# Recurrence roots of the last tile, softmax denominators, and layer-1 scheduling around the third query pair and the gate slabs

A Trainium2 kernel in raw Bass, reviewed for correctness before it was run.

## The reference

~~~python
import jax
import jax.numpy as jnp
from jax import lax
import numpy as np
D_MODEL = 1024
BATCH = 1
SEQ = 256
DEPTH = 2
GRID_W = 64
CTX_LEN = 256
EPS = 1e-6
NEG_INF = -1e30
D_A = 1024
K_A = 3
N_HEADS = 8
N_KV = 2
HEAD_DIM = 128
GROUP = N_HEADS // N_KV
Q_W = N_HEADS * HEAD_DIM
KV_W = N_KV * HEAD_DIM
WINDOW = 128
BLOCK = 128
ROPE_THETA = 10000.0
D_C = 1024
K_C = 4
LRU_BLOCKS = 8
LRU_BS = D_C // LRU_BLOCKS
LRU_C = 8.0
D_D = 1024
K_D = 31
N_BRANCH = 4
D_FF = -(-8 * D_MODEL // (3 * 256)) * 256
SPLIT_SIZES = (D_A, D_A, D_A, Q_W, KV_W, KV_W, D_C, D_C, D_D, D_D, N_BRANCH * D_MODEL)
N_IN = 3 * D_A + Q_W + 2 * KV_W + 2 * D_C + 2 * D_D + N_BRANCH * D_MODEL
kernel_name = 'hybrid_parallel_dit_block'
def _rmsnorm(x, g):
    x32 = x.astype(jnp.float32)
    y = x32 * lax.rsqrt(jnp.mean(jnp.square(x32), axis=-1, keepdims=True) + EPS)
    return (y * g.astype(jnp.float32)).astype(x.dtype)
def _layernorm(x, g, b):
    x32 = x.astype(jnp.float32)
    mu = jnp.mean(x32, axis=-1, keepdims=True)
    var = jnp.mean(jnp.square(x32 - mu), axis=-1, keepdims=True)
    y = (x32 - mu) * lax.rsqrt(var + EPS) * g.astype(jnp.float32) + b.astype(jnp.float32)
    return y.astype(x.dtype)
def _modulate(x, g, shift, scale):
    return _rmsnorm(x, g) * (1.0 + scale) + shift
def _dwconv(x, w):
    k = w.shape[0]
    left = k // 2
    return lax.conv_general_dilated(
        x, w[:, None, :].astype(x.dtype), window_strides=(1,),
        padding=[(left, k - 1 - left)],
        dimension_numbers=('NWC', 'WIO', 'NWC'),
        feature_group_count=x.shape[-1])
def _split_cols(p):
    cuts, acc = [], 0
    for s in SPLIT_SIZES[:-1]:
        acc += s
        cuts.append(acc)
    return jnp.split(p, cuts, axis=-1)
def _heads(t, n):
    return t.reshape(t.shape[0], t.shape[1], n, HEAD_DIM)
def _axial_rope(n_tok):
    rows = n_tok // GRID_W
    row = jnp.repeat(jnp.arange(rows), GRID_W).astype(jnp.float32)
    col = jnp.tile(jnp.arange(GRID_W), rows).astype(jnp.float32)
    half = HEAD_DIM // 2
    inv_freq = ROPE_THETA ** (-jnp.arange(0, half, 2, dtype=jnp.float32) / half)
    ang_r = row[:, None] * inv_freq[None, :]
    ang_c = col[:, None] * inv_freq[None, :]
    ang = jnp.concatenate([ang_r, ang_r, ang_c, ang_c], axis=-1)
    return jnp.cos(ang), jnp.sin(ang)
def _rotate(t, cos, sin):
    t1, t2, t3, t4 = jnp.split(t, 4, axis=-1)
    t_rot = jnp.concatenate([-t2, t1, -t4, t3], axis=-1)
    return (t * cos[:, None, :] + t_rot * sin[:, None, :]).astype(t.dtype)
def _band(t, nb):
    tb = t.reshape(t.shape[0], nb, BLOCK, t.shape[2], t.shape[3])
    tp = jnp.pad(tb, ((0, 0), (1, 1), (0, 0), (0, 0), (0, 0)))
    return jnp.concatenate([tp[:, :-2], tp[:, 1:-1], tp[:, 2:]], axis=2)
def _window_attention(q, k, v, kc, vc, sink):
    B, L = q.shape[0], q.shape[1]
    nb = L // BLOCK
    n_loc = 3 * BLOCK
    n_ctx = kc.shape[1]
    scale = HEAD_DIM ** -0.5
    qb = q.reshape(B, nb, BLOCK, N_KV, GROUP, HEAD_DIM)
    kb, vb = _band(k, nb), _band(v, nb)
    s_loc = jnp.einsum('bnqkgd,bnskd->bnkgqs', qb, kb, preferred_element_type=jnp.float32) * scale
    blk = jnp.arange(nb)[:, None]
    qpos = blk * BLOCK + jnp.arange(BLOCK)[None, :]
    kpos = (blk - 1) * BLOCK + jnp.arange(n_loc)[None, :]
    valid = ((jnp.abs(qpos[:, :, None] - kpos[:, None, :]) <= WINDOW)
             & (kpos[:, None, :] >= 0) & (kpos[:, None, :] < L))
    s_loc = jnp.where(valid[None, :, None, None], s_loc, NEG_INF)
    s_ctx = jnp.einsum('bnqkgd,bskd->bnkgqs', qb, kc, preferred_element_type=jnp.float32) * scale
    s_sink = jnp.broadcast_to(sink.astype(jnp.float32).reshape(1, 1, N_KV, GROUP, 1, 1), s_loc.shape[:-1] + (1,))
    p = jax.nn.softmax(jnp.concatenate([s_loc, s_ctx, s_sink], axis=-1), axis=-1).astype(v.dtype)
    o = (jnp.einsum('bnkgqs,bnskd->bnqkgd', p[..., :n_loc], vb)
         + jnp.einsum('bnkgqs,bskd->bnqkgd', p[..., n_loc:n_loc + n_ctx], vc))
    return o.reshape(B, L, Q_W)
def _context_attention(q, k, v, sink):
    B, Lc = q.shape[0], q.shape[1]
    qg = q.reshape(B, Lc, N_KV, GROUP, HEAD_DIM)
    s = jnp.einsum('bqkgd,bskd->bkgqs', qg, k, preferred_element_type=jnp.float32) * (HEAD_DIM ** -0.5)
    s_sink = jnp.broadcast_to(sink.astype(jnp.float32).reshape(1, N_KV, GROUP, 1, 1), s.shape[:-1] + (1,))
    p = jax.nn.softmax(jnp.concatenate([s, s_sink], axis=-1), axis=-1)[..., :Lc].astype(v.dtype)
    o = jnp.einsum('bkgqs,bskd->bqkgd', p, v)
    return o.reshape(B, Lc, Q_W)
def _linear_scan(a, b, reverse):
    def combine(e1, e2):
        a1, b1 = e1
        a2, b2 = e2
        return a1 * a2, a2 * b1 + b2
    return lax.associative_scan(combine, (a, b), axis=1, reverse=reverse)
def _rglru_gates(u, wa, ba, wx, bx, lam):
    B, L, C = u.shape
    ub = u.reshape(B, L, LRU_BLOCKS, LRU_BS)
    r = jax.nn.sigmoid(jnp.einsum('blnc,ncd->blnd', ub, wa, preferred_element_type=jnp.float32).reshape(B, L, C)
                       + ba.astype(jnp.float32))
    i = jax.nn.sigmoid(jnp.einsum('blnc,ncd->blnd', ub, wx, preferred_element_type=jnp.float32).reshape(B, L, C)
                       + bx.astype(jnp.float32))
    log_a = -LRU_C * jax.nn.softplus(-lam.astype(jnp.float32)) * r
    a = jnp.exp(log_a)
    b = jnp.sqrt(-jnp.expm1(2.0 * log_a)) * (i * u.astype(jnp.float32))
    return a, b
def _rglru_direction(uc, u, wa, ba, wx, bx, lam, reverse):
    ac, bc = _rglru_gates(uc, wa, ba, wx, bx, lam)
    _, hc = _linear_scan(ac, bc, reverse)
    h0 = hc[:, 0] if reverse else hc[:, -1]
    a, b = _rglru_gates(u, wa, ba, wx, bx, lam)
    a_cum, h = _linear_scan(a, b, reverse)
    return hc, h + a_cum * h0[:, None, :]
def _rglru_bidir(uc, u, wa, ba, wx, bx, lam):
    hc_f, h_f = _rglru_direction(uc, u, wa[0], ba[0], wx[0], bx[0], lam[0], False)
    hc_b, h_b = _rglru_direction(uc, u, wa[1], ba[1], wx[1], bx[1], lam[1], True)
    return (hc_f + hc_b).astype(u.dtype), (h_f + h_b).astype(u.dtype)
def _short_conv(b_gate, c_gate, u, w):
    return b_gate * _dwconv(c_gate * u, w)
def _conformer_conv(u_val, u_gate, w, bias, g, beta):
    z = _dwconv(u_val * jax.nn.sigmoid(u_gate), w) + bias
    return jax.nn.silu(_layernorm(z, g, beta))
def _merge(gate_logits, ys, w_out):
    B, L = gate_logits.shape[0], gate_logits.shape[1]
    g = jax.nn.sigmoid(gate_logits).reshape(B, L, N_BRANCH, D_MODEL)
    y = jnp.stack(ys, axis=2)
    return jnp.sum(g * y, axis=2) @ w_out
def _swiglu(h, w_in, w_out):
    gate, up = jnp.split(h @ w_in, 2, axis=-1)
    return (jax.nn.silu(gate) * up) @ w_out
def _mix_sublayer(h, hc, cos, sin, need_ctx, w_in, conv_a, sink, conv_c, conv_c_b, lru_wa, lru_ba,
                  lru_wx, lru_bx, lru_lam, conv_d, conv_d_b, ln_d_g, ln_d_b,
                  w_a_out, w_b_out, w_c_out, w_d_out, w_out):
    a_b, a_c, a_u, q, k, v, r_g, r_u, d_v, d_g, gl = _split_cols(h @ w_in)
    ca_b, ca_c, ca_u, cq, ck, cv, cr_g, cr_u, cd_v, cd_g, cgl = _split_cols(hc @ w_in)
    kc, vc = _heads(ck, N_KV), _heads(cv, N_KV)
    y_b = _window_attention(_rotate(_heads(q, N_HEADS), cos, sin), _rotate(_heads(k, N_KV), cos, sin),
                            _heads(v, N_KV), kc, vc, sink)
    u = _dwconv(r_u, conv_c) + conv_c_b
    uc = _dwconv(cr_u, conv_c) + conv_c_b
    rec_c, rec = _rglru_bidir(uc, u, lru_wa, lru_ba, lru_wx, lru_bx, lru_lam)
    ys = (_short_conv(a_b, a_c, a_u, conv_a) @ w_a_out,
          y_b @ w_b_out,
          (jax.nn.gelu(r_g) * rec) @ w_c_out,
          _conformer_conv(d_v, d_g, conv_d, conv_d_b, ln_d_g, ln_d_b) @ w_d_out)
    out = _merge(gl, ys, w_out)
    if not need_ctx:
        return out, None
    ys_c = (_short_conv(ca_b, ca_c, ca_u, conv_a) @ w_a_out,
            _context_attention(_heads(cq, N_HEADS), kc, vc, sink) @ w_b_out,
            (jax.nn.gelu(cr_g) * rec_c) @ w_c_out,
            _conformer_conv(cd_v, cd_g, conv_d, conv_d_b, ln_d_g, ln_d_b) @ w_d_out)
    return out, _merge(cgl, ys_c, w_out)
def setup_inputs(seed: int = 0) -> dict:
    key = jax.random.key(seed)
    ks = iter(jax.random.split(key, 40))
    f32 = jnp.float32
    def nrm(shape, scale):
        return jax.random.normal(next(ks), shape, f32) * scale
    u = jax.random.uniform(next(ks), (DEPTH, 2, D_C), f32, 0.9, 0.999)
    s = u ** (1.0 / LRU_C)
    lam = jnp.log(s) - jnp.log1p(-s)
    return {
        'x': nrm((BATCH, SEQ, D_MODEL), 1.0),
        'c': nrm((BATCH, D_MODEL), 1.0),
        'ctx': nrm((BATCH, CTX_LEN, D_MODEL), 1.0),
        'c_ctx': nrm((D_MODEL,), 1.0),
        'w_mod': nrm((DEPTH, D_MODEL, 6 * D_MODEL), 0.5 * D_MODEL ** -0.5),
        'b_mod': nrm((DEPTH, 6 * D_MODEL), 0.02),
        'g_mix': 1.0 + nrm((DEPTH, D_MODEL), 0.02),
        'w_in': nrm((DEPTH, D_MODEL, N_IN), D_MODEL ** -0.5),
        'conv_a': nrm((DEPTH, K_A, D_A), K_A ** -0.5),
        'sink': nrm((DEPTH, N_HEADS), 0.5),
        'conv_c': nrm((DEPTH, K_C, D_C), K_C ** -0.5),
        'conv_c_b': nrm((DEPTH, D_C), 0.02),
        'lru_wa': nrm((DEPTH, 2, LRU_BLOCKS, LRU_BS, LRU_BS), LRU_BS ** -0.5),
        'lru_ba': nrm((DEPTH, 2, D_C), 0.02),
        'lru_wx': nrm((DEPTH, 2, LRU_BLOCKS, LRU_BS, LRU_BS), LRU_BS ** -0.5),
        'lru_bx': nrm((DEPTH, 2, D_C), 0.02),
        'lru_lam': lam,
        'conv_d': nrm((DEPTH, K_D, D_D), K_D ** -0.5),
        'conv_d_b': nrm((DEPTH, D_D), 0.02),
        'ln_d_g': 1.0 + nrm((DEPTH, D_D), 0.02),
        'ln_d_b': nrm((DEPTH, D_D), 0.02),
        'w_a_out': nrm((DEPTH, D_A, D_MODEL), D_A ** -0.5),
        'w_b_out': nrm((DEPTH, Q_W, D_MODEL), Q_W ** -0.5),
        'w_c_out': nrm((DEPTH, D_C, D_MODEL), D_C ** -0.5),
        'w_d_out': nrm((DEPTH, D_D, D_MODEL), D_D ** -0.5),
        'w_out': nrm((DEPTH, D_MODEL, D_MODEL), D_MODEL ** -0.5),
        'g_ffn': 1.0 + nrm((DEPTH, D_MODEL), 0.02),
        'w_ffn_in': nrm((DEPTH, D_MODEL, 2 * D_FF), D_MODEL ** -0.5),
        'w_ffn_out': nrm((DEPTH, D_FF, D_MODEL), D_FF ** -0.5),
        'g_final': 1.0 + nrm((D_MODEL,), 0.02),
    }
def reference(x, c, ctx, c_ctx, w_mod, b_mod, g_mix, w_in, conv_a, sink, conv_c, conv_c_b, lru_wa, lru_ba,
              lru_wx, lru_bx, lru_lam, conv_d, conv_d_b, ln_d_g, ln_d_b, w_a_out, w_b_out, w_c_out, w_d_out,
              w_out, g_ffn, w_ffn_in, w_ffn_out, g_final):
    cos, sin = _axial_rope(x.shape[1])
    xc = ctx
    for l in range(DEPTH):
        need_ctx = l < DEPTH - 1
        m = jax.nn.silu(c) @ w_mod[l] + b_mod[l]
        mc = jax.nn.silu(c_ctx) @ w_mod[l] + b_mod[l]
        sh1, sc1, gt1, sh2, sc2, gt2 = jnp.split(m[:, None, :], 6, axis=-1)
        csh1, csc1, cgt1, csh2, csc2, cgt2 = jnp.split(mc[None, None, :], 6, axis=-1)
        o, oc = _mix_sublayer(
            _modulate(x, g_mix[l], sh1, sc1), _modulate(xc, g_mix[l], csh1, csc1), cos, sin, need_ctx,
            w_in[l], conv_a[l], sink[l], conv_c[l], conv_c_b[l], lru_wa[l], lru_ba[l], lru_wx[l], lru_bx[l],
            lru_lam[l], conv_d[l], conv_d_b[l], ln_d_g[l], ln_d_b[l], w_a_out[l], w_b_out[l], w_c_out[l],
            w_d_out[l], w_out[l])
        x = x + gt1 * o
        x = x + gt2 * _swiglu(_modulate(x, g_ffn[l], sh2, sc2), w_ffn_in[l], w_ffn_out[l])
        if need_ctx:
            xc = xc + cgt1 * oc
            xc = xc + cgt2 * _swiglu(_modulate(xc, g_ffn[l], csh2, csc2), w_ffn_in[l], w_ffn_out[l])
    return _rmsnorm(x, g_final)
_drawn_inputs = setup_inputs
def setup_inputs(seed=0):
    import zlib
    import numpy as np
    out = dict(_drawn_inputs(seed))
    spreads = {}
    factors = {'g_mix': 3.714,
     'sink': 8.0,
     'lru_ba': 48.656,
     'lru_bx': 37.798,
     'conv_d_b': 38.489,
     'ln_d_g': 64.0,
     'ln_d_b': 64.0,
     'g_ffn': 7.502,
     'g_final': 8.419,
     'conv_c_b': 3.563}
    for name, (base, spread) in spreads.items():
        noise = np.random.default_rng([zlib.crc32(name.encode()), seed]).standard_normal(out[name].shape)
        drawn = base * np.exp(spread * noise) if base else spread * noise
        out[name] = jnp.asarray(drawn.astype(out[name].dtype))
    for name, factor in factors.items():
        out[name] = (out[name] * factor).astype(out[name].dtype)
    return out
~~~

## The kernel before

This version passed the check below.

Parts that the change does not touch are left out, as marked.

~~~python
from contextlib import ExitStack
import numpy as np
import concourse.bass as bass
from concourse import mybir
P = 128
F32 = mybir.dt.float32
F32R = mybir.dt.float32r
ALU = mybir.AluOpType
ACT = mybir.ActivationFunctionType
AX = mybir.AxisListType
ds = bass.ds
DEPTH = 2
D = 1024
KC = D // P
NX = 256
NC = 256
NT = NX + NC
HEADS, KVH, HD = 8, 2, 128
SCALE = float(HD) ** -0.5
EPS = 1e-6
TAPS_A, TAPS_C, TAPS_D = 3, 4, 31
FF_TILES = 22
FF_PARTS = (8, 8, 6)
PAD = 15
SEG = NX + 2 * PAD
GW = 2 * SEG
UROW = NT + 4
SLAB = KC * 2 * P
HALF = SLAB // 2
SHORT = FF_PARTS[-1] * P
LAST_OUT = f"ff_out{len(FF_PARTS) - 1}"
NMOD = 6 * KC // 2
MOD_FIRST = 2 * KC // 2
UNIT_RUN = [("a_out", 3, 4), ("d_out", 0, 4), ("w_out", 0, 1), ("ff_in0", 0, 4), ("ff_out0", 0, 2), ("ff_in1", 0, 4),
            ("ff_out1", 0, 2), ("ff_in2", 0, 2)]
UNIT_AT = {at: w for w, at in enumerate((name, i) for name, lo, hi in UNIT_RUN for i in range(lo, hi))}
UNIT_PARTS = {("a_out", 5): [(0, 0)], ("a_out", 6): [(0, 1)], ("a_out", 7): [(1, 0)], ("d_out", 0): [(1, 1)],
# ... lines 38 to 40 left out
UNIT_BATCHES = [(0, 2), (2, 6), (6, 8), (8, 20)]
CONV_SHARES = {"c_out": (5, 5, 5, 5, 5, 5, 5, 3), "b_out": (4, 5, 5, 5, 5, 5, 5, 5), "a_cu": (4,) * 8, "a_b": (4, 4, 4, 3)}
CONV_EARLY = sum(CONV_SHARES["c_out"])
# ... lines 44 to 56 left out
POOL_WHOLE = ("c_in", "kv", "q", "d_in", "c_out", "b_out", "a_cu", "a_b", "w_out")
WARM_UP = (2, 3)
GELU_C = 0.7978845608028654
GELU_A = 0.044715
NEG = -1e30
# ... lines 62 to 67 left out
NPRM = _at
STAGES = [("c_in", 8), ("kv", 2), ("q", 4), ("d_in", 8), ("c_out", 8), ("b_out", 8), ("a_cu", 8), ("a_b", 4),
# ... lines 70 to 72 left out
LAYER_SLABS = sum(n for _, n in STAGES)
# ... lines 74 to 99 left out
ATTENTION = [[("t0", 8), ("t1", 10), ("o01", 13), ("t2", 13), ("o2", 16)],
             [("t0", 10), ("t1", 12), ("o01", 16)]]
LATE = 3
# ... lines 103 to 109 left out
def build(nc, stream, modw, lruw, xT, cT, prm, rope, consts, outT):
    with ExitStack() as ctx:
        def sb(name, n, dt=F32):
            return ctx.enter_context(nc.sbuf_tensor(name, [P, n], dt))
# ... lines 114 to 116 left out
        def sem(name):
            return ctx.enter_context(nc.semaphore(name))
        X = sb("X", KC * NT)
        HH = sb("HH", KC * UROW, F32R)
        HL = sb("HL", KC * UROW, F32R)
        ZH = sb("ZH", KC * NT, F32R)
        ZL = sb("ZL", KC * NT, F32R)
        S, SR = sb_and_rounded("S", KC * NT)
        G = sb("G", KC * GW)
        CD = sb("CD", KC * NT)
        PADA, PADR = sb_and_rounded("PADA", 2 * GW)
        RAW = sb("RAW", 2 * SLAB)
        WH = sb("WH", 2 * SLAB, F32R)
        WL = sb("WL", 2 * SLAB, F32R)
        TMP, TMPR = sb_and_rounded("TMP", 7 * NT)
        PRM = sb("PRM", DEPTH * NPRM)
        ROPE = sb("ROPE", 2 * NX)
        CST = sb("CST", 5 * P + 2)
        MOD = sb("MOD", 2 * 48)
        AMP = sb("AMP", 2 * 2 * KC)
        CIN = sb("CIN", 2 * KC)
        SILC = sb("SILC", 32 * KC + 30)
        SELB = sb("SELB", 32)
        SG = sb("SG", 2 * KC)
        LC = sb("LC", 2 * 16)
        LT = sb("LT", 5 * 16)
        EPST = sb("EPST", 2)
        WARM = sb("WARM", 1)
        BD2 = sb("BD2", KC)
        SM = sb("SM", 3 * 14)
        PS = ctx.enter_context(nc.psum_tensor("PS", [P, 8, 512], F32))
        HB = LT[:, 32:64]
        EPSC, EPS4 = EPST[:, 0:1], EPST[:, 1:2]
        IDENT, ONES, ROT = CST[:, 0:P], CST[:, P:2 * P], CST[:, 2 * P:3 * P]
        TRI = [CST[:, 3 * P:4 * P], CST[:, 4 * P:5 * P]]
        COS, SIN = ROPE[:, 0:NX], ROPE[:, NX:2 * NX]
        def tmp(i, a=0, b=NT):
            return TMP[:, i * NT + a:i * NT + b]
        KT = [tmp(0), tmp(1)]
        KH = [SR[:, t * NT:(t + 1) * NT] for t in range(2)]
        KL = [TMPR[:, t * NT:(t + 1) * NT] for t in range(2)]
        def values(at, kv, c):
            first = (at + c // 2) * NT + (c % 2) * 256 + kv * P
            return SR[:, first:first + P]
        PR = [tmp(4).rearrange("p (c t) -> p c t", c=2),
              G[:, 7 * GW:8 * GW].rearrange("p (c t) -> p c t", c=2)[:, :, PAD:PAD + NX]]
        PTH = [TMPR[:, (5 + u) * NT:(6 + u) * NT] for u in range(2)]
        PTL = [PADR[:, u * NT:(u + 1) * NT] for u in range(2)]
        QH = [SR[:, (2 + s) * NT:(3 + s) * NT] for s in range(2)]
        QL = [TMPR[:, (2 + s) * NT:(3 + s) * NT] for s in range(2)]
        MROW = [tmp(6, 0, NX), tmp(6, NX, NT)]
        ALT = [CD[:, 0:NT], tmp(2), CD[:, NT:2 * NT], tmp(3), tmp(5), tmp(6), PADA[:, 0:NT], PADA[:, NT:2 * NT]]
        KR = [CD[:, 4 * NT:5 * NT], CD[:, 5 * NT:6 * NT]]
        QR = [[S[:, (6 + t) * NT + s * NX:(6 + t) * NT + s * NX + NX] for t in range(2)] for s in range(2)]
        def lru(n, j, w=NT):
            if n == KC - 1 and j in (0, 2):
                return row(CD, KC - 2 + j // 2, w)
            return (ALT[j] if n % 2 else S[:, j * NT:(j + 1) * NT])[:, 0:w]
        def ctx_first(ap):
            return ap.rearrange("p (c t) -> p c t", c=2)[:, ::-1]
        def par(l, name, i=0, n=1):
            return PRM[:, ds(i + (l * NPRM + _cols[name]), n)] if not isinstance(i, int) else \
                PRM[:, l * NPRM + _cols[name] + i:l * NPRM + _cols[name] + i + n]
        def row(t, j, w=NT, a=0):
            return t[:, j * NT + a:j * NT + a + w] if isinstance(j, int) else t[:, ds(j * NT + a, w)]
        def urow(t, k, c, w=NX, a=0):
            at = k * UROW + c * (NX + 2) + a
            return t[:, at:at + w]
        def ushift(t, c):
            return t[:, 0:KC * UROW].rearrange("p (k n) -> p k n", n=UROW)[:, :, c * (NX + 2) + NX:(c + 1) * (NX + 2)]
        def shift_of(c):
            return MOD[:, c * 48 + 24:c * 48 + 24 + KC].unsqueeze(2).broadcast_to([P, KC, 2])
        def ubank(t, c, w=NX, a=0):
            return PS[:, ((4, 6), (5, 1))[t][c], a:a + w]
        def scratch(nm, k, c, c_all):
            if nm == "n1":
                return bank(2 + 2 * (k % 2) + c, NX)
            if c_all == 1:
# ... lines 195 to 209 left out
        MOD_HOMES = [S[:, 0:SLAB], S[:, SLAB:2 * SLAB], CD[:, 0:SLAB], CD[:, SLAB:2 * SLAB],
                     RAW[:, SLAB:2 * SLAB], TMP[:, 2 * NT:6 * NT], G[:, 0:SLAB], G[:, SLAB:2 * SLAB]]
        MOD_ORDER = [j + h * (MOD_FIRST // 2) for j in range(MOD_FIRST // 2) for h in range(2)]
        UNIT_HOMES = [G[:, 0:2 * SLAB], CD[:, 0:2 * SLAB]]
        ACROSS = tmp(5)
        SQUARES = [PADA[:, 0:NT], PADA[:, NT:2 * NT], tmp(0), tmp(1), ROPE[:, :]]
# ... lines 216 to 232 left out
        def stage_sems(l):
            a = {}
            def st(name, names=""):
                a[name] = Steps(sem(f"{name}_{l}"), names)
            def both(name, names, turns):
# ... lines 238 to 267 left out
            both("ab_a", "z0 z1", KC // 2)
            st("ab_v", "p0 l0 l1" if l else "e0 e1 p0 p1 l0")
            for nm in ("co", "ao", "do"):
                both(f"{nm}_a", "sg", KC)
            st("bo_a", "sg")
            both("ao_v", "t", KC)
            both("do_v", "t", KC)
            st("bo_v", "s")
            again("kv_a", "c0 sw v0 v1 x0 x1 h0 h1")
            again("kv_v", "a0 a1 b0 s0 b1 s1 vl l0 l1")
            st("q_a", "sw x0 x1" if l == 0 else "sw")
            st("q_v", "a0 b0 s0 b1 s1")
            ctx_unit = l == 0
            st("di_qs")
            both("di_ql", "q", KC)
            st("di_l", "p0 p1 p2" if ctx_unit else "p0 p1")
            st("di_a", "p0 e0 p1 e1 t0 " + ("p2a p2 e2 " if ctx_unit else "") + "t1 " + ("t2 " if ctx_unit else "") + "th")
            both("di_z", "z", KC)
            st("di_v", "k0 m0 s0 n0 f0 k1 m1 s1 n1 f1 d0 r0 q0 d1 r1 q1 " + ("m2 s2 n2 f2 d2 r2 q2a q2" if ctx_unit else ""))
            st("di_s", " ".join(f"s{u}" for u in range(2 + ctx_unit)))
            st("di_p", " ".join(x for x, _ in ATTENTION[l] if x[0] in "to"))
            tiles = range(KC)
            again("ln_v", " ".join([f"a{k}" for k in tiles[1:]] + ["mu"] + [f"c{k}" for k in tiles] + [f"v{k}" for k in tiles[1:]]
                                + ["rstd", "n0"]
                                + [f"n{k} s{k - 1}" for k in tiles if k > 0] + [f"s{KC - 1}"]))
            again("ln_a", " ".join([f"q{k}" for k in tiles] + ["rms"] + [f"g{k}" for k in tiles]))
            again("ln_p", "mean var")
            st("ln_h")
            st("ln_l")
            st("pad_v")
            st("ws_a")
            st("ws_v")
            for nm in ("wo", "fo"):
                st(f"{nm}_v", "x0")
            for f in range(len(FF_PARTS)):
                both(f"fi{f}_a", "sg zh", FF_PARTS[f])
                both(f"fi{f}_v", "p z", FF_PARTS[f])
            return a
        L = []
# ... lines 307 to 316 left out
        def out_of(e, l, stage, n):
            e.wait_ge(slab_out[n % 2], pair_base(l, stage) + n // 2 + 2)
        def swap_home(l, n):
            return 6 if l and n == 3 else 6 + n % 2
        def head_query(l, n):
# ... lines 322 to 444 left out
        def _(pe):
# ... lines 446 to 545 left out
            FH, FZ = (ZH, ZL, 0), (HH, HL, 0)
# ... lines 547 to 650 left out
            for l in range(DEPTH):
                a = L[l]
                W = seqs_of(l) * NX
                if l > 0:
                    pe.wait_ge(a["mod_v"].sem, a["mod_v"].at(0, "m1"))
                b = pair_base(l, "c_in")
                def ru_rg(i, s, ready=None):
# ... lines 658 to 709 left out
                PTHS = TMPR[:, 5 * NT:7 * NT].rearrange("p (u k t) -> p u k t", u=2, k=4)
                PTLS = PADR[:, 0:2 * NT].rearrange("p (u k t) -> p u k t", u=2, k=4)
# ... lines 712 to 734 left out
                for n in range(HEADS):
# ... lines 736 to 747 left out
                    for x, steps in parts + [("", 2 * KC)]:
# ... lines 749 to 756 left out
                        if x == "s2":
                            pe.wait_ge(a["q_v"].sem, a["q_v"].at(2, "s1"))
                            scores(n, 2, kv, s)
                        elif x == "late":
                            if n == 1 and l:
                                pe.wait_ge(a["q_v"].sem, a["q_v"].at(2, "s1"))
                            weigh(n - 1, late, (n - 1) // (HEADS // KVH))
                        elif x:
                            if n == 0 and x == "o01":
                                pe.wait_ge(a["q_v"].sem, a["q_v"].at(3, "s1"))
                            turn(n, int(x[1])) if x[0] == "t" else weigh(n, x, kv)
                stage(l, "c_out", [(H, W), (Z, W)], before=lambda k: pe.wait_ge(a["ci_l"].sem, k + 1), pairs=(0, 3))
                b = pair_base(l, "c_out") + 3
                for s in range(2):
                    slab(b, s, [(H, W), (Z, W)], order=(1, 0) if s and l == 0 else (0, 1), halves=1)
                stage(l, "b_out", [(H, W), (Z2 if l else Z, W)], before=lambda k: pe.wait_ge(a["bz_l"].sem, a["bz_l"].at(k, "z")))
                stage(l, "a_cu", [(H, W), (H, W)])
                stage(l, "a_b", [(H, W), (H, W)])
                lv, la, lp = a["ln_v"], a["ln_a"], a["ln_p"]
                stage(l, "a_out", [(H, W), (Z, W)], before=lambda k: pe.wait_ge(a["ab_v"].sem, a["ab_v"].at(k // 2, f"l{k % 2}")) if l else out_of(pe, l, "a_b", k // 2),
                      pairs=(0, 1))
                pe.wait_ge(lv.sem, lv.at(0, f"a{KC - 1}"))
# ... lines 779 to 784 left out
                for s in range(2):
                    slab(b, s, [(H, W), (Z, W)], order=(1, 0) if s else (0, 1), halves=1)
                stage(l, "d_out", [(H, W), (Z, W)], before=lambda k: pe.wait_ge(a["ln_l"].sem, k + 1), pairs=(0, 3))
                if l == 0:
                    unit_columns(0)
                b = pair_base(l, "d_out") + 3
                for s in range(2):
                    slab(b, s, [(H, W), (Z, W)], order=(1, 0) if s else (0, 1), halves=1)
                stage_and_sums(l, "w_out", KC, lambda k: pe.wait_ge(a["ws_v"].sem, k + 1), l, "n2", W, W)
                for f, nf in enumerate(FF_PARTS):
                    if f == 0:
# ... lines 796 to 798 left out
                        if l == 0:
                            slab(b + 1, 0, [(FH, W), (FH, W)], halves=1, free=0, between=lambda: pe.wait_ge(slab_out[0], b + 2))
                            slab(b + 1, 1, [(FH, W), (FH, W)], halves=1)
                        else:
# ... lines 803 to 813 left out
        def _(act):
            def fn(out, in_, f, **kw):
                return nc.scalar.activation(out, in_, f, **kw)
            def high(m, s, halves=range(2), half=HALF):
                act.wait_ge(raw_loaded[s], 16 * m + 16)
                for h in halves:
                    x = slice(s * SLAB + h * half, s * SLAB + (h + 1) * half)
                    fn(WH[:, x], RAW[:, x], ACT.Copy).then_inc(hi_done[s], 1)
            def tiles(m, s, t=1):
                act.wait_ge(tile_done[s], 2 * m + (t + 1))
            warmed = [0]
# ... lines 825 to 903 left out
            def norm_root(l, nm, c_all):
                na, np_ = L[l][nm + "_a"].sem, L[l][nm + "_p"].sem
                act.wait_ge(np_, 1)
                fn(tmp(0, 0, c_all * NX // P), bank(7, c_all * NX // P), ACT.Sqrt, scale=1.0 / D, bias=EPSC).then_inc(na, 1)
                diagonals(L[l][nm + "_v"].sem, c_all * NX // P)
            def diagonals(inverse, m):
# ... lines 910 to 945 left out
            act.wait_ge(L[0]["n1_p"].sem, 1)
            fn(tmp(0), bank(7), ACT.Sqrt, scale=1.0 / D, bias=EPSC).then_inc(L[0]["n1_a"].sem, 1)
            high(0, 0)
            for p in range(MOD_FIRST // 2):
                mod_copy(p, p)
                norm_high(0, "n1", 0, 2, range(2 * p, 2 * p + 2))
            for l in range(DEPTH):
                a = L[l]
                C = seqs_of(l)
                W = C * NX
                if l > 0:
                    norm_root(l, "n1", 2)
                    high(pair_base(l, "c_in"), 1)
                    norm_high(l, "n1", 0, 2)
                else:
                    high(0, 1)
                av, aa = a["ci_v"], a["ci_a"]
                ks = a["kv_a"]
                b = pair_base(l, "c_in")
                fa, fv = a["cf_a"], a["cf_v"]
                def front(n):
                    s, m = n % 2, b + n // 2
                    act.wait_ge(tile_done[s], 2 * m + 1)
                    fn(padded(n, 2), seqs(bank(2 * s), 2), ACT.Copy).then_inc(fa.sem, 1)
                    tiles(m, s)
                    act.wait_ge(slab_out[1 - s], m + (1 + s))
                    fn(tmp(4, 0, W), bank(2 * s + 1, W), ACT.Square).then_inc(fa.sem, 1)
                def roots(n):
                    for d in range(2):
                        act.wait_ge(aa.sem, aa.at(n, f"a{d}"))
                        fn(lru(n, 2 * d), lru(n, 4 + d), ACT.Sqrt).then_inc(a["ci_s"].sem, 1)
                def gelu(n):
                    s = n % 2
                    act.wait_ge(fv.sem, fv.at(n, "p"))
                    fn(seqs(tmp(4, 0, W), C), padded(n, C), ACT.Tanh, scale=GELU_C * GELU_A).then_inc(fa.sem, 1)
                def decays(n):
                    act.wait_ge(a["ci_p"].sem, n + 1)
                    if n > 1:
                        act.wait_ge(a["ci_l"].sem, n - 1)
                    for j, name in enumerate(("r", "i")):
                        for d in range(2):
                            out = lru(n, 2 * d + j)
                            fn(seqs(out, 2) if d else ctx_first(out), seqs(bank(4 + 2 * d + j), 2), ACT.Tanh, scale=0.5,
                               bias=hb(n + 16 * j + 8 * d)).then_inc(aa.sem, 1)
                    for d in range(2):
                        act.wait_ge(aa.sem, aa.at(n, f"r{d}"))
                        fn(lru(n, 4 + d), lru(n, 2 * d), ACT.Tanh, scale=lc(1, n, d), bias=lc(1, n, d)).then_inc(aa.sem, 1)
                    for d in range(2):
                        fn(lru(n, 6 + d), lru(n, 2 * d), ACT.Exp, scale=lc(0, n, d), bias=lc(0, n, d)).then_inc(aa.sem, 1)
                def z_high(n):
                    act.wait_ge(a["ci_r"].sem, a["ci_r"].at(n, "y"))
                    fn(row(ZH, n, W), lru(n, 5, W), ACT.Copy).then_inc(a["ci_h"].sem, 1)
                for n in range(KC):
                    s, m = n % 2, b + n // 2
# ... lines 1000 to 1032 left out
                for t in range(2):
                    fn(KT[t][:, NX:NT], KR[t][:, NX:NT], ACT.Copy).then_inc(ks.sem, 1)
                act.wait_ge(a["kv_v"].sem, a["kv_v"].at(0, "s1"))
                act.wait_ge(ks.sem, ks.at(0, "x1"))
                for t in range(2):
# ... lines 1038 to 1042 left out
                def q_in(n, s, m):
                    qs = a["q_a"].sem
                    if n == 0:
                        act.wait_ge(a["kv_v"].sem, a["kv_v"].at(0, "s1"))
                    if n > 1:
                        act.wait_ge(a["q_v"].sem, a["q_v"].at(2 if n == 3 and l else n - 2, "s1"))
                    if n == 2 and l:
                        act.wait_ge(a["di_ql"].sem, a["di_ql"].at(0, "q"))
                    swapped(PS[:, 2 * s:2 * s + 2, :], swap_home(l, n)).then_inc(qs, 1)
                    if l == 0:
                        for t in range(2):
# ... lines 1054 to 1060 left out
                for n in range(3):
# ... lines 1062 to 1065 left out
                    if n == 1:
                        act.wait_ge(a["q_v"].sem, a["q_v"].at(0, "s1" if l else "s0"))
                        stage_q(0, 0)
                    high(b + n // 2 + 1, n % 2, range(l, 2))
# ... lines 1070 to 1097 left out
                def d_in(n, s, m, more=True):
                    def turned(u):
                        act.wait_ge(dp.sem, dp.at(n, f"t{u}"))
                        if u == 2:
                            act.wait_ge(dp.sem, dp.at(n, "o01"))
                        if (n, u) == (0, 1):
                            act.wait_ge(a["ci_l"].sem, KC)
                        fn(PTH[u % 2], bank(4 + u), ACT.Copy).then_inc(da.sem, 1)
                    for u in range(2):
                        if n > 0:
                            probs(n, u)
                    if more:
                        stage_q(n + 1, 1 - s)
                    if n > 0:
                        head_out(n - 1)
                    turned(0)
                    if units == 3:
                        probs(n, 2)
                    turned(1)
                    if units == 3:
                        turned(2)
                    if l > 0:
                        tiles(m, s)
                        high(m + 1, s)
                    tiles(m, s)
                    fn(padded(n, C), seqs(bank(2 * s + 1, W), C), ACT.Tanh, scale=0.5).then_inc(da.sem, 1)
                    if l == 0:
                        high(m + 1, s)
                b = pair_base(l, "d_in")
                act.wait_ge(a["q_v"].sem, a["q_v"].at(2, "s1"))
                for n in range(KC):
                    d_in(n, n % 2, b + n // 2, more=n < KC - 1)
                head_out(KC - 1)
                table(ACT.Sigmoid)
                if l:
                    b = pair_base(l, "c_out")
                    act.wait_ge(a["di_z"].sem, a["di_z"].at(KC - 1, "z"))
                    for n in range(KC):
                        s, m = n % 2, b + n // 2
                        tiles(m, s)
                        high(m + 1, s)
                        all_out(act, l, "c_out")
                        gate("co")(n, s, m)
# ... lines 1141 to 1179 left out
                act.wait_ge(lp.sem, lp.at(0, "var"))
                fn(tmp(5, 0, W), bank(5, W), ACT.Sqrt, scale=1.0 / D, bias=EPS4).then_inc(la.sem, 1)
                if l:
                    tiles(b, 0)
# ... lines 1184 to 1246 left out
                for f in range(len(FF_PARTS)):
# ... lines 1248 to 1252 left out
                    def unscaled_in(m):
                        tiles(m, 0)
                        for c in range(C):
                            ue = a["un_e"]
                            act.wait_ge(ue.sem, ue.at(0, f"r0{c}"))
                            last = fn(tmp(0, c * NX, (c + 1) * NX), ubank(0, c), ACT.Sigmoid, bias=SM[:, c:c + 1])
                        last.then_inc(fa.sem, 1)
# ... lines 1260 to 1268 left out
            act.wait_ge(fin_p, 1)
            fn(tmp(0, 0, NX // P), bank(7, NX // P), ACT.Sqrt, scale=1.0 / D, bias=EPSC).then_inc(fin_a, 1)
            diagonals(fin_v, NX // P)
        @block.vector
        def _(dve):
            V = nc.vector
            def tt(out, x, y, op):
                return V.tensor_tensor(out, x, y, op)
            def stt(out, x, sc, y, op0, op1):
                return V.scalar_tensor_tensor(out, x, sc, y, op0, op1)
            def ts(out, x, s1, s2, op0, op1=None):
                return V.tensor_scalar(out, x, s1, s2, op0, op1) if op1 is not None else V.tensor_scalar(out, x, s1, None, op0)
            MUL, ADD, SUB, MAX = ALU.mult, ALU.add, ALU.subtract, ALU.max
# ... lines 1282 to 1356 left out
            def decay_rates(l):
                la, lv = L[l]["lam_a"], L[l]["lam_v"]
                k0, y, pos, z, z2 = (LT[:, 0:16], LT[:, 16:32], LT[:, 32:48], LT[:, 48:64], LT[:, 64:80])
                dve.wait_ge(la.sem, 2)
                ts(pos, par(l, "lam", 0, 16), -1.0, 0.0, MUL, MAX).then_inc(lv.sem, 1)
                ts(k0, y, 2.0, None, ADD).then_inc(lv.sem, 1)
                dve.wait_ge(lv.sem, lv.at(0, "den"))
                V.reciprocal(z, k0).then_inc(lv.sem, 1)
                dve.wait_ge(lv.sem, lv.at(0, "inv"))
                tt(z, z, y, MUL).then_inc(lv.sem, 1)
                dve.wait_ge(lv.sem, lv.at(0, "z"))
                tt(z2, z, z, MUL).then_inc(lv.sem, 1)
                dve.wait_ge(lv.sem, lv.at(0, "z2"))
                ts(k0, z2, 1.0 / 15, None, MUL).then_inc(lv.sem, 1)
                for j in range(6, 0, -1):
                    dve.wait_ge(lv.sem, lv.at(0, f"p{j}"))
                    stt(k0, k0, 1.0 / (2 * j + 1), z2, ADD, MUL).then_inc(lv.sem, 1)
                dve.wait_ge(lv.sem, lv.at(0, "p0"))
                stt(k0, k0, 1.0, z, ADD, MUL).then_inc(lv.sem, 1)
                dve.wait_ge(lv.sem, lv.at(0, "log"))
                stt(k0, k0, 2.0, pos, MUL, ADD).then_inc(lv.sem, 1)
                dve.wait_ge(lv.sem, lv.at(0, "sp"))
                for j, f in enumerate((-4.0, 2.0)):
                    ts(LC[:, 16 * j:16 * j + 16], k0, f, None, MUL).then_inc(lv.sem, 1)
                ts(HB, par(l, "ba", 0, 32), 0.5, None, MUL).then_inc(lv.sem, 1)
                dve.wait_ge(lv.sem, lv.at(0, "hb"))
            V.memset(EPSC, EPS).then_inc(eps_set, 1)
# ... lines 1384 to 1395 left out
            for l in range(DEPTH):
                a = L[l]
                C = seqs_of(l)
                W = C * NX
# ... lines 1400 to 1405 left out
                def amplitudes(which, g, off, after, last, vectors=2):
# ... lines 1407 to 1410 left out
                    dve.wait_ge(mv.sem, mv.at(0, last))
                ts(BD2[:, :], par(l, "conv_d_b", 0, KC), 2.0, None, MUL).then_inc(mv.sem, 1)
                def inverse_root(nm, c_all):
                    dve.wait_ge(a[nm + "_a"].sem, KC + 1)
# ... lines 1415 to 1483 left out
                if l > 0:
                    inverse_root("n1", 2)
                    norm("n1", 0, 0, 2)
                def conv(out, src_at, n, c, name, taps, step, first_bias=None, some=None):
                    o = seqs(out, c)
                    for k in some or range(taps):
# ... lines 1490 to 1524 left out
                def weights(n):
                    for d in range(2):
                        dve.wait_ge(aa.sem, aa.at(n, f"i{d}"))
                        u, i = tmp(n % 2), lru(n, 2 * d + 1)
                        stt(seqs(i, 2), seqs(i, 2), 1.0, seqs(u, 2) if d else ctx_first(u), ADD, MUL).then_inc(av.sem, 1)
                def sums(n):
                    for d in range(2):
                        dve.wait_ge(aa.sem, aa.at(n, f"a{d}"))
                        dve.wait_ge(av.sem, av.at(n, f"iu{d}"))
                        x = lru(n, 2 * d + 1)
                        stt(x, lru(n, 6 + d), 1.0, x, ADD, MUL).then_inc(av.sem, 1)
                def driven(n, d):
                    return bank(4 + d) if n == KC - 1 else lru(n, 2 * d + 1)
                def drives(n):
                    for d in range(2):
                        dve.wait_ge(a["ci_s"].sem, a["ci_s"].at(n, f"s{d}"))
                        dve.wait_ge(av.sem, av.at(n, f"w{d}"))
                        tt(driven(n, d), lru(n, 2 * d + 1), lru(n, 2 * d), MUL).then_inc(ar.sem, 1)
                def scans(n):
                    for d in range(2):
                        dve.wait_ge(ar.sem, ar.at(n, f"b{d}"))
                        h, x, c = lru(n, 4 + d), driven(n, d), lru(n, 6 + d)
                        if d:
                            h, x, c = h[:, ::-1], x[:, ::-1], c[:, ::-1]
                        V.tensor_tensor_scan(h, c, x, 0.0, MUL, ADD).then_inc(ar.sem, 1)
                def outputs(n):
                    dve.wait_ge(ar.sem, ar.at(n, "h1"))
                    tt(seqs(lru(n, 0, W), C), ctx_first(lru(n, 4))[:, 0:C], seqs(lru(n, 5, W), C), ADD).then_inc(ar.sem, 1)
                    dve.wait_ge(ar.sem, ar.at(n, "rec"))
                    dve.wait_ge(slab_out[n % 2], b + n // 2 + 2)
                    stt(seqs(lru(n, 5, W), C), seqs(lru(n, 0, W), C), 0.25, padded(n, C), MUL, MUL).then_inc(ar.sem, 1)
                def z_out(n):
                    dve.wait_ge(a["ci_h"].sem, n + 1)
                    z_low(n, W, lru(n, 5, W)).then_inc(a["ci_l"].sem, 1)
                b = pair_base(l, "c_in")
                for n in range(KC):
# ... lines 1561 to 1592 left out
                def cosines(sa, sv, n, s, out):
                    for t in range(2):
                        dve.wait_ge(sa.sem, sa.at(n, f"x{t}" if "x0" in sa.names else "sw"))
                        tt(out(t), bank(2 * s + t, NX), COS, MUL).then_inc(*((slab_out[s], 1) if t else (sv.sem, 1)))
                def turned(sv, sa, n, home, out, total=None):
                    dve.wait_ge(sa.sem, sa.at(n, "sw"))
                    for t in range(2):
# ... lines 1600 to 1617 left out
                for t in range(2):
                    dve.wait_ge(ks.sem, ks.at(0, f"h{t}"))
                    tt(KL[t], KT[t], KH[t].bitcast(F32), SUB).then_inc(kv.sem, 1)
                def query(n, t):
                    return row(CD, 2 * n + t, NX)
                def q_low(n):
# ... lines 1624 to 1646 left out
                def maxima(n, u):
                    sink = par(l, "sink", n)
                    def step(ins, name):
                        ins.then_inc(dv.sem, 1)
                        dve.wait_ge(dv.sem, dv.at(n, name))
                    mx, mm_, nm, _, es, _, _ = scalars(u)
                    dve.wait_ge(a["di_s"].sem, a["di_s"].at(n, f"s{u}"))
                    if u < 2:
                        far = bank(4 + u, P, (1 - u) * P)
                        step(tt(far, far, TRI[u], ADD), f"k{u}")
                        step(V.reduce_max(mx, bank(4 + u), AX.X), f"m{u}")
                    else:
                        step(V.reduce_max(mx, seqs(bank(6), 2), AX.X), "m2")
                    step(ts(mm_, mx, SCALE, sink, MUL, MAX), f"s{u}")
                    ts(nm, mm_, -1.0, None, MUL).then_inc(dv.sem, 1)
                    ts(es, mm_, -1.0, sink, MUL, ADD).then_inc(dv.sem, 1)
                def normalised(n, u):
                    def step(ins, name):
                        ins.then_inc(dv.sem, 1)
                        dve.wait_ge(dv.sem, dv.at(n, name))
                    _, _, _, dn, es, d2, rd = scalars(u)
                    dve.wait_ge(da.sem, da.at(n, f"e{u}"))
                    step(tt(d2, dn, es, ADD), f"d{u}")
                    step(V.reciprocal(rd, d2), f"r{u}")
                    if u < 2:
                        ts(PR[u], seqs(bank(4 + u), 2) if l and n == 0 else PR[u], rd, None, MUL).then_inc(dv.sem, 1)
                    else:
                        for j in range(2):
                            h = PR[0][:, j]
                            ts(h, h, SM[:, 14 * u + 12 + j:14 * u + 13 + j], None, MUL).then_inc(dv.sem, 1)
                for u in range(2):
                    maxima(0, u)
                for u in range(2):
                    normalised(0, u)
                if units == 3:
                    maxima(0, 2)
                dve.wait_ge(tile_done[1], 2 * (pair_base(l, "q") + 1) + 2)
                cosines(a["q_a"], a["q_v"], 3, 1, lambda t: query(3, t))
                turned(a["q_v"], a["q_a"], 3, swap_home(l, 3), lambda t: query(3, t))
                if units == 3:
                    normalised(0, 2)
                z_out(KC - 1)
                def turned_low(n, u):
                    dve.wait_ge(da.sem, da.at(n, f"t{u}"))
                    tt(PTL[u % 2], bank(4 + u), PTH[u % 2].bitcast(F32), SUB).then_inc(a["di_l"].sem, 1)
                def d_in_slab(n, s, m):
                    if n > 0:
                        for u in range(2):
                            maxima(n, u)
                        for u in range(2):
                            normalised(n, u)
                    if units == 3:
                        if n > 0:
                            maxima(n, 2)
                        turned_low(n, 0)
                        if n > 0:
                            normalised(n, 2)
                        turned_low(n, 1)
                        if n < HEADS - 1:
                            q_low(n + 1)
                        turned_low(n, 2)
                    else:
                        if n < HEADS - 1:
                            q_low(n + 1)
                        for u in range(2):
                            turned_low(n, u)
                    dve.wait_ge(tile_done[s], 2 * m + 2)
                    dve.wait_ge(da.sem, da.at(n, "th"))
                    stt(padded(n, C), padded(n, C), 1.0, seqs(bank(2 * s, W), C), ADD, MUL).then_inc(slab_out[s], 1)
                b = pair_base(l, "d_in")
                for n in range(KC):
                    d_in_slab(n, n % 2, n // 2 + b)
                def conv_d(taps):
                    sv = a["cd"].sem
                    for i, k in taps:
                        for t in range(2):
                            j = 2 * i + t
                            acc = seqs(bank(4 + i % 2, W, t * W) if l else bank(4 + 2 * (i % 2) + t, W), C)
                            w = par(l, "conv_d", j + 8 * k)
                            out = seqs(row(CD, j, W), C) if k == TAPS_D - 1 else acc
                            if k > 0:
                                dve.wait_ge(sv, 2 * conv_order().index((i, k - 1)) + t + 1)
# ... lines 1729 to 1765 left out
                for n in range(KC):
# ... lines 1767 to 1775 left out
                    for k in range(TAPS_A):
# ... lines 1777 to 1783 left out
                        src, w = seq[:, 0:C, PAD + k - TAPS_A // 2:PAD + k - TAPS_A // 2 + NX], par(l, "conv_a", n + 8 * k)
                        (stt(o, src, w, acc, MUL, ADD) if k else ts(o, src, w, None, MUL)).then_inc(sv.sem, 1)
                        conv_d(taps[2 + k:3 + k])
                    conv_d(taps[2 + TAPS_A:])
# ... lines 1788 to 1830 left out
                dve.wait_ge(lp.sem, lp.at(0, "mean"))
                ts(bank(4, W), bank(4, W), 1.0 / D, None, MUL).then_inc(lv.sem, 1)
                dve.wait_ge(lv.sem, lv.at(0, "mu"))
                for k in range(KC):
# ... lines 1835 to 1959 left out
                for f in range(len(FF_PARTS)):
# ... lines 1961 to 1969 left out
                    def unscaled_in():
                        ue = a["un_e"]
                        for t in range(2):
                            for c in range(C):
                                ts(SM[:, 2 * t + c:2 * t + c + 1], ubank(t, c, 1, NX), 1.0, None, MUL).then_inc(ue.sem, 1)
                        dve.wait_ge(a["un_h"].sem, a["un_h"].at(0, "root"))
                        for t in range(2):
# ... lines 1977 to 1984 left out
                        dve.wait_ge(fv.sem, fv.at(0, "p"))
                        dve.wait_ge(ue.sem, ue.at(0, f"r1{C - 1}"))
                        for c in range(C):
                            half = slice(c * NX, (c + 1) * NX)
# ... lines 1989 to 2008 left out
            for k in range(KC):
                stt(CD[:, k * NX:(k + 1) * NX], row(X, k, NX), par(0, "g_final", k), bank(7, NX), MUL, MUL)\
                    .then_inc(fin_v, 1)
def slab_tiles(w, c0, c1=None, r0=0):
    cols = [c0, c0 + P if c1 is None else c1]
    rows = min(w.shape[0] - r0, D)
# ... lines 2015 to 2070 left out
def kernel(**inputs):
# ... lines 2072 to 2093 left out
    args = [nc.dram_tensor("in_" + k, v.shape, F32, kind="ExternalInput").ap() for k, v in arrays.items()]
    out = nc.dram_tensor("outT", (P, KC * NX), F32, kind="ExternalOutput").ap()
# ... lines 2096 to 2100 left out
~~~

## The change

The change shortens the path from the recurrence through attention into the `d_in` stage. The last channel tile's square roots go straight into the PSUM banks that already hold its drive products, and the softmax denominators are formed with per-partition scalar adds. In layer 1 the gate's tanh is issued before the next weight slab's high copy. The last query pair's rotary sum is pushed behind the first head's transposed-probability low parts, so that those leave VectorE sooner.

~~~diff
--- before.py
+++ after.py
@@ -171,8 +171,10 @@
         def lru(n, j, w=NT):
             if n == KC - 1 and j in (0, 2):
                 return row(CD, KC - 2 + j // 2, w)
             return (ALT[j] if n % 2 else S[:, j * NT:(j + 1) * NT])[:, 0:w]
+        def root_home(n, d):
+            return bank(4 + d) if n == KC - 1 else lru(n, 2 * d)
         def ctx_first(ap):
             return ap.rearrange("p (c t) -> p c t", c=2)[:, ::-1]
         def par(l, name, i=0, n=1):
             return PRM[:, ds(i + (l * NPRM + _cols[name]), n)] if not isinstance(i, int) else \
@@ -282,9 +284,9 @@
             both("di_ql", "q", KC)
             st("di_l", "p0 p1 p2" if ctx_unit else "p0 p1")
             st("di_a", "p0 e0 p1 e1 t0 " + ("p2a p2 e2 " if ctx_unit else "") + "t1 " + ("t2 " if ctx_unit else "") + "th")
             both("di_z", "z", KC)
-            st("di_v", "k0 m0 s0 n0 f0 k1 m1 s1 n1 f1 d0 r0 q0 d1 r1 q1 " + ("m2 s2 n2 f2 d2 r2 q2a q2" if ctx_unit else ""))
+            st("di_v", "k0 m0 s0 n0 f0 k1 m1 s1 n1 f1 d0 r0 q0 d1 r1 q1 " + ("m2 s2 n2 f2 d2a d2 r2 q2a q2" if ctx_unit else ""))
             st("di_s", " ".join(f"s{u}" for u in range(2 + ctx_unit)))
             st("di_p", " ".join(x for x, _ in ATTENTION[l] if x[0] in "to"))
             tiles = range(KC)
             again("ln_v", " ".join([f"a{k}" for k in tiles[1:]] + ["mu"] + [f"c{k}" for k in tiles] + [f"v{k}" for k in tiles[1:]]
@@ -972,9 +974,9 @@
                     fn(tmp(4, 0, W), bank(2 * s + 1, W), ACT.Square).then_inc(fa.sem, 1)
                 def roots(n):
                     for d in range(2):
                         act.wait_ge(aa.sem, aa.at(n, f"a{d}"))
-                        fn(lru(n, 2 * d), lru(n, 4 + d), ACT.Sqrt).then_inc(a["ci_s"].sem, 1)
+                        fn(root_home(n, d), lru(n, 4 + d), ACT.Sqrt).then_inc(a["ci_s"].sem, 1)
                 def gelu(n):
                     s = n % 2
                     act.wait_ge(fv.sem, fv.at(n, "p"))
                     fn(seqs(tmp(4, 0, W), C), padded(n, C), ACT.Tanh, scale=GELU_C * GELU_A).then_inc(fa.sem, 1)
@@ -1115,15 +1117,11 @@
                         probs(n, 2)
                     turned(1)
                     if units == 3:
                         turned(2)
-                    if l > 0:
-                        tiles(m, s)
-                        high(m + 1, s)
                     tiles(m, s)
                     fn(padded(n, C), seqs(bank(2 * s + 1, W), C), ACT.Tanh, scale=0.5).then_inc(da.sem, 1)
-                    if l == 0:
-                        high(m + 1, s)
+                    high(m + 1, s)
                 b = pair_base(l, "d_in")
                 act.wait_ge(a["q_v"].sem, a["q_v"].at(2, "s1"))
                 for n in range(KC):
                     d_in(n, n % 2, b + n // 2, more=n < KC - 1)
@@ -1538,9 +1536,9 @@
                 def drives(n):
                     for d in range(2):
                         dve.wait_ge(a["ci_s"].sem, a["ci_s"].at(n, f"s{d}"))
                         dve.wait_ge(av.sem, av.at(n, f"w{d}"))
-                        tt(driven(n, d), lru(n, 2 * d + 1), lru(n, 2 * d), MUL).then_inc(ar.sem, 1)
+                        tt(driven(n, d), lru(n, 2 * d + 1), root_home(n, d), MUL).then_inc(ar.sem, 1)
                 def scans(n):
                     for d in range(2):
                         dve.wait_ge(ar.sem, ar.at(n, f"b{d}"))
                         h, x, c = lru(n, 4 + d), driven(n, d), lru(n, 6 + d)
@@ -1665,9 +1663,11 @@
                         ins.then_inc(dv.sem, 1)
                         dve.wait_ge(dv.sem, dv.at(n, name))
                     _, _, _, dn, es, d2, rd = scalars(u)
                     dve.wait_ge(da.sem, da.at(n, f"e{u}"))
-                    step(tt(d2, dn, es, ADD), f"d{u}")
+                    if u == 2:
+                        step(ts(d2[:, 0:1], dn[:, 0:1], es[:, 0:1], None, ADD), "d2a")
+                    step(ts(d2[:, u // 2:], dn[:, u // 2:], es[:, u // 2:], None, ADD), f"d{u}")
                     step(V.reciprocal(rd, d2), f"r{u}")
                     if u < 2:
                         ts(PR[u], seqs(bank(4 + u), 2) if l and n == 0 else PR[u], rd, None, MUL).then_inc(dv.sem, 1)
                     else:
@@ -1681,10 +1681,10 @@
                 if units == 3:
                     maxima(0, 2)
                 dve.wait_ge(tile_done[1], 2 * (pair_base(l, "q") + 1) + 2)
                 cosines(a["q_a"], a["q_v"], 3, 1, lambda t: query(3, t))
-                turned(a["q_v"], a["q_a"], 3, swap_home(l, 3), lambda t: query(3, t))
                 if units == 3:
+                    turned(a["q_v"], a["q_a"], 3, swap_home(l, 3), lambda t: query(3, t))
                     normalised(0, 2)
                 z_out(KC - 1)
                 def turned_low(n, u):
                     dve.wait_ge(da.sem, da.at(n, f"t{u}"))
@@ -1709,8 +1709,10 @@
                         if n < HEADS - 1:
                             q_low(n + 1)
                         for u in range(2):
                             turned_low(n, u)
+                        if n == 0:
+                            turned(a["q_v"], a["q_a"], 3, swap_home(l, 3), lambda t: query(3, t))
                     dve.wait_ge(tile_done[s], 2 * m + 2)
                     dve.wait_ge(da.sem, da.at(n, "th"))
                     stt(padded(n, C), padded(n, C), 1.0, seqs(bank(2 * s, W), C), ADD, MUL).then_inc(slab_out[s], 1)
                 b = pair_base(l, "d_in")
~~~

## The check

The check is the build for the chip, then a run in the instruction-level simulator with its race detector on. The run must end, and the outputs must be finite and agree with the reference within bounds. The ways it can end:

A. it passes
B. a data race: two accesses to the same memory (SBUF, PSUM or DRAM) that nothing orders, a PSUM bank conflict among them
C. a semaphore race: a wait that different increments can meet, or an increment or clear that is not ordered with a wait and can change what the wait sees
D. deadlock or hang: instructions wait on each other for ever, whether the build finds the cycle, the simulator stops, or the run times out
E. NaN or inf turns up in an output or on the way
F. wrong values: finite, but they differ from the reference by more than the check allows
G. a read of memory that was never written or still holds another tile's data, or an access out of bounds
H. the build refuses the kernel: no space, an operand or instruction that the hardware rules do not allow, or a check of the builder such as low-precision accumulation
I. the chip stops the program with an error

## The review, before the run

The context code is partly elided, so some orderings are inferred from the visible waits.

**Order of VectorE work in layer 1 (least trusted).** `turned(..., 3, swap_home(l, 3), ...)` used to run before `z_out(KC - 1)` and all of `d_in_slab(0)`. It now follows `turned_low(0, 0)` and `turned_low(0, 1)`.
- Anything that relied on `di_l` of head 0, `ci_l` or `di_ql` of head 1 to imply that query pair 3 was finished has lost that ordering.
- The shared resource is swap bank 6 (`6 if l and n == 3`). The dangerous party would be a PE write to bank 6 after `di_l` of head 0. Of the `q_v` steps, the delayed `weigh(n - 1, late, ...)` at n = 1 waits only for `q_v.at(2, "s1")`.
- In layer 0, `o01` waits for `q_v.at(3, "s1")`, and pair 3 has home 7 there. `s2` waits for `q_v.at(2, "s1")`, and pair 2 has home 6. So attention output lives in bank 7 and unit 2 in bank 6.
- Layer 1 has no unit 2. Moving pair 3's home to 6 keeps bank 7 clear for the output. Bank 7 was last used by pair 1, which the wait on pair 2 covers. Bank 6 then appears to have no other user in that window.

**Deadlock around that move.**
- The moved call needs `sw` of pair 3. `cosines` already waited for that step in layer 1.
- `turned_low(0, 1)` needs ACT's `turned(1)`, which needs PE's `t1` at step 12 and `ci_l` at `KC`. `z_out(KC - 1)` still precedes the slab.
- If PE waits for `q_v.at(3, "s1")` at `o01`, that point is after `t1`, so there is no cycle.
- The five `q_v` steps keep their order. Pair 3 is complete before VectorE starts `d_in_slab(1)`, and its queries are only heads 6 and 7.
- Layer 0 (`units == 3`) keeps its old order. The new call sits in the `else` branch under `n == 0`, so it runs exactly once.

**Roots in PSUM.**
- For n = 7 ACT now writes `bank(4 + d)`. Gates r0 and i0 occupied banks 4 and 5 and are read by ACT in `decays`.
- `roots` waits for `aa.at(n, f"a{d}")`, the Exp step issued after all four gate reads, so both banks are free.
- VectorE reads them only after `ci_s.at(n, f"s{d}")`. The multiply is in place on identical elements with a single PSUM input.
- ACT may write bank 5 while VectorE works in bank 4, which are different banks.
- Scans already read these banks in the previous version, so the later PE score writes already had to wait for the scans.
- The K swap appears to share bank 6 with q pair 0, since `q_in(0)` waits for `kv_v` `s1`. It does not touch banks 4 and 5.
- `lru(7, 0)` and `lru(7, 2)` lose one writer and one reader. `sums` still waits for Exp before `outputs` overwrites row 6 of CD.
- The size is 512 fp32, one full bank, with a 4-byte dtype.

**Denominators.**
- `u // 2` is 0, 0, 1. Units 0 and 1 do one [P,1] add. Unit 2 does column 0 as `d2a` and column 1 as `d2`.
- Both columns are written before `reciprocal` reads `d2`, and both steps are waited on.
- The scalar operand `es` and the sums `dn` are guarded by `da.at(n, f"e{u}")`.
- Layer 0 now has 25 names and 25 increments per head: 16 for units 0 and 1, then m2 s2 n2 f2 d2a d2 r2 q2a q2. Layer 1 stays at 16. All visible consumers look up by name.

**Tanh before `high` in layer 1.**
- Both follow the same `tiles(m, s)` wait. `high` still makes two `hi_done` increments per slab and still runs after PE has finished both tiles.
- Layer 0 already used this order. Tanh depends on nothing that the following `high` produces. The dropped first `tiles` wait was a duplicate.

**Numerics.** The values are the same fp32 values and only their storage and order change. No new uninitialised read appears.

A 80%, B 11%, C 1%, D 3%, E 1%, F 2%, G 1%, H 1%, I 0%.

Forecast: A

## The result

The version passed the check. It also gave the right result on a Trainium2 chip.

## An earlier try

An earlier version of this change deadlocked:

~~~text
DeadlockException: Deadlock detected!
simulate(): machine quiescent with 29 timeline(s) still parked — deadlock:
  core 0 I-12775: parked on SemWait { wait: SyncWait { sync_type: semaphore, id: 225, ant_name: Some("ci_l_1"), wait_mode: sem_ge_imm, wait_value: Some(8), wait_reg: None }, receive_overhead_ns: 8 }
  core 0 I-12777: parked on DeviceAcquire { device: Engine { engine: Activation, component: WAIT_STAGE }, role: OTHER, parts: DeviceParts { mask: 65535, mode: 0 } }
  core 0 I-12779: parked on DeviceAcquire { device: Engine { engine: Activation, component: WAIT_STAGE }, role: OTHER, parts: DeviceParts { mask: 65535, mode: 0 } }
  core 0 I-12780: parked on DeviceAcquire { device: Engine { engine: Activation, component: WAIT_STAGE }, role: OTHER, parts: DeviceParts { mask: 65535, mode: 0 } }
  core 0 I-12782: parked on DeviceAcquire { device: Engine { engine: Activation, component: WAIT_STAGE }, role: OTHER, parts: DeviceParts { mask: 65535, mode: 0 } }
  core 0 I-12784: parked on DeviceAcquire { device: Engine { engine: Activation, component: WAIT_STAGE }, role: OTHER, parts: DeviceParts { mask: 65535, mode: 0 } }
[cut]
~~~

From that version to this one:

~~~diff
--- before.py
+++ after.py
@@ -1679,19 +1679,19 @@
                 for u in range(2):
                     normalised(0, u)
                 if units == 3:
                     maxima(0, 2)
                 dve.wait_ge(tile_done[1], 2 * (pair_base(l, "q") + 1) + 2)
                 cosines(a["q_a"], a["q_v"], 3, 1, lambda t: query(3, t))
                 if units == 3:
                     turned(a["q_v"], a["q_a"], 3, swap_home(l, 3), lambda t: query(3, t))
                     normalised(0, 2)
-                    z_out(KC - 1)
+                z_out(KC - 1)
                 def turned_low(n, u):
                     dve.wait_ge(da.sem, da.at(n, f"t{u}"))
                     tt(PTL[u % 2], bank(4 + u), PTH[u % 2].bitcast(F32), SUB).then_inc(a["di_l"].sem, 1)
                 def d_in_slab(n, s, m):
                     if n > 0:
                         for u in range(2):
                             maxima(n, u)
                         for u in range(2):
                             normalised(n, u)
@@ -1706,19 +1706,18 @@
                             q_low(n + 1)
                         turned_low(n, 2)
                     else:
                         if n < HEADS - 1:
                             q_low(n + 1)
                         for u in range(2):
                             turned_low(n, u)
                         if n == 0:
                             turned(a["q_v"], a["q_a"], 3, swap_home(l, 3), lambda t: query(3, t))
-                            z_out(KC - 1)
                     dve.wait_ge(tile_done[s], 2 * m + 2)
                     dve.wait_ge(da.sem, da.at(n, "th"))
                     stt(padded(n, C), padded(n, C), 1.0, seqs(bank(2 * s, W), C), ADD, MUL).then_inc(slab_out[s], 1)
                 b = pair_base(l, "d_in")
                 for n in range(KC):
                     d_in_slab(n, n % 2, n // 2 + b)
                 def conv_d(taps):
                     sv = a["cd"].sem
                     for i, k in taps:
~~~

## Which parts matter

Each of these was run through the same check:

- the change without its part at lines 976 to 1125 (from `fn(lru(n, 2 * d), lru(n, 4 + d), ACT.Sqrt).then_inc(a["ci_s"].sem, 1)`) of the kernel before: gave wrong values ("output 0 (1, 256, 1024): relative error 1.306e+00 (under 2e-2 is asked for); farthest at (0, 219, 661): -68.64186096191406 for 17.29620361328125")
- the change without its part at lines 1542 to 1542 (from `tt(driven(n, d), lru(n, 2 * d + 1), lru(n, 2 * d), MUL).then_inc(ar.se`) of the kernel before: gave wrong values ("output 0 (1, 256, 1024): relative error 8.416e-01 (under 2e-2 is asked for); farthest at (0, 170, 661): -41.33121871948242 for 7.846382141113281")

## Why

**Where `z_out(KC - 1)` sits.** In VectorE's order, the layer-1 lines run `cosines(..., 3, 1, ...)`, then `z_out(KC - 1)`, then `d_in_slab(0)` with `turned_low(0, 0)`, `turned_low(0, 1)` and the moved `turned(...)`. In ScalarE's order, `turned(0)` comes first, then inside `turned(1)` the line `act.wait_ge(a["ci_l"].sem, KC)`, then the copy into `PTH[1]` that signals `t1`. The eighth `ci_l` increment is `z_out(KC - 1)`. In this version it lies ahead of every wait on head 0's `t` steps, so ScalarE's wait can be met.

The earlier try had `z_out(KC - 1)` below `turned(...)` in the `n == 0` branch for layer 1. There VectorE reached `turned_low(0, 1)` first and waited for `t1`. ScalarE would signal `t1` only after `ci_l` reached 8, and that increment lay behind VectorE's own wait. The report shows this wait: `ci_l_1`, `sem_ge_imm`, value 8. The wait has a purpose. Tile 7's product is `lru(7, 5)`, which is `ALT[5]` or `tmp(6)`, the columns of `TMPR` that `PTH[1]` overwrites. `z_out` must read them first.

**The moved rotary sum.** `turned(...)` for pair 3 only completes queries of heads 6 and 7. VectorE finishes it before `d_in_slab(1)`, and ScalarE's later heads appear to depend on VectorE's work for those heads, though the waits in `probs` lie in omitted lines. Only `turned` moved. `cosines`, whose second increment is on `slab_out[s]`, stayed in place, so the release of banks 2 and 3 and the order on `slab_out[1]` are unchanged. The sum reads bank 6, the home that `swap_home` gives pair 3 in layer 1. Pair 2 shares that home, and `q_in` already waits for pair 2 before pair 3 is swapped.

**Roots in PSUM.** For tile 7, ScalarE writes `root_home(n, d)`, and VectorE waits on `ci_s.at(n, f"s{d}")` before reading it. The gates in banks 4 and 5 are read by the `Tanh` calls in `decays`. The `Sqrt` follows these in ScalarE's order and waits for `a{d}`. The multiply takes one operand from SBUF and one from PSUM, and the Trainium skill's PSUM page allows VectorE only one tensor input from PSUM.

Writer and reader must change together. Without the part of the change that holds the new `Sqrt` destination, `drives` read whatever was left in banks 4 and 5, and the relative error was 1.306. That run also put back the old tanh order, but the mismatched address is what the code offers as the cause of the wrong values. Without the change to `drives`, VectorE read `lru(7, 2 * d)`, which still held the gate's tanh, and the error was 0.8416. Both were finite: stale bytes, not unwritten ones.

**Denominators.** Units 0 and 1 make one add. Unit 2 makes two, `d2a` on column 0 and `d2` on the rest. Both go through `step`, which increments and waits, so `V.reciprocal(rd, d2)` sees both columns. The layer-0 list gained exactly the one name for the one added increment. Adding a single scalar column to both columns would have given the second column the wrong sink term (not run).

**Tanh before `high`.** The same `tiles(m, s)` wait precedes both, and the removed wait was identical.

**Not settled.** PE's waits that release banks 4 and 5 to head 0's scores, and the full list of users of bank 6, lie in omitted lines. The passing run covers them; the printed code does not show them.

## On a chip

The version also gave the right result on a Trainium2 chip, so little stays open for this input. The skill's PSUM page says a collision of two engines in one bank and quadrant raises an error and can return wrong data, and that result speaks only for the timing of the run shown.

## The review in hindsight

The forecast was right. The deciding step was the deadlock bullet: `turned_low(0, 1)` needs ScalarE's `turned(1)`, which needs "`ci_l` at `KC`", and "`z_out(KC - 1)` still precedes the slab". The earlier try failed on exactly that order, so the review followed the true chain, and it named the reordered VectorE block as the place to trust least.

The pairing of the `Sqrt` destination with the operand of `drives` was also closed through `ci_s`. The two runs with a part left out show that this pairing carries the result. The count of 25 steps for layer 0 is correct.

One gap is real but harmless: the review noted the `ci_l` wait without saying what it protects. `lru(7, 5)` and `PTH[1]` are both the columns of `tmp(6)`, so the wait could not be dropped to free the order.

## What to carry to other kernels

When work is moved later within one engine's order, list every semaphore that work increments and find each wait on it in the other engines. If an instruction now ahead of the moved work depends on a waiter whose value cannot be reached without the moved increment, the kernel deadlocks, as the earlier try did. When a value gets a new home, change writer and reader as a pair: each one alone left the run finite but wrong. Where such a wait exists, find the bytes it protects before moving either side.
